# A change to a kernel

A Trainium2 kernel in Tile. Each change is traced through the code before it is run; then its result is given, and at the end why.

## The inputs

From the reference program:

~~~python
D_MODEL = 1024
BATCH = 1
SEQ = 512
DEPTH = 2
DEC_BATCH = 8
DEC_SEQ = 4
PAST_LEN = 2048
PAGE_SIZE = 128
HEAD_DIM = 64
N_MIXERS = 2
N_A_LAYERS = (DEPTH + 1) // 2
N_B_LAYERS = DEPTH // 2
WINDOWS = (128, 512, 2048)
DILATIONS = (1, 4, 16)
N_GROUPS = 3
GROUP_HEADS = 4
A_HEADS = N_GROUPS * GROUP_HEADS
A_KEYS = WINDOWS[0] // DILATIONS[0] + 1
A_QKV = 3 * A_HEADS * HEAD_DIM
A_OUT = GROUP_HEADS * HEAD_DIM
Q_BLOCK = 128
N_MEM = 256
MEM_HEADS = 4
MEM_W = MEM_HEADS * HEAD_DIM
RWKV_W = 3 * D_MODEL // 4
RWKV_HEADS = RWKV_W // HEAD_DIM
LORA_DECAY = 64
LORA_A = 64
C_SHIFT = 3 * RWKV_W + LORA_DECAY + LORA_A
GN_EPS = 64e-5
A_GATE = A_OUT + MEM_W
A_IN = A_QKV + MEM_W + A_GATE
B_GATE = RWKV_W + MEM_W
B_IN = C_SHIFT + MEM_W + B_GATE
N_BUCKETS = 32
MAX_DISTANCE = WINDOWS[-1]
RMS_EPS = 1e-6
NEG_INF = -1e30
SCALE = HEAD_DIM ** -0.5
kernel_name = "hybrid_dilated_rwkv7_memory_decoder_step"
~~~

The reference program's inputs, by name, type and shape:

~~~text
x_prompt: float32 [1, 512, 1024]
x_sample: float32 [8, 4, 1024]
mem_prompt: float32 [1, 256, 1024]
cache_mem_kv: float32 [2, 8, 256, 2, 4, 64]
cache_win0: float32 [1, 8, 128, 2, 4, 64]
cache_win1: float32 [1, 8, 512, 2, 4, 64]
cache_win2: float32 [1, 8, 2048, 2, 4, 64]
state_wkv: float32 [1, 8, 12, 64, 64]
state_shift: float32 [1, 8, 2432]
norm_pre: float32 [2, 1024]
norm_post: float32 [2, 1024]
norm_mem: float32 [2, 1024]
w_mem_kv: float32 [2, 1024, 512]
rel_bias: float32 [32, 12]
w_in_a: float32 [1, 1024, 3072]
w_out_a: float32 [1, 512, 1024]
w_in_b: float32 [1, 1024, 3712]
w_out_b: float32 [1, 1024, 1024]
rwkv_mu: float32 [1, 2432]
rwkv_w0: float32 [1, 768]
rwkv_w_up: float32 [1, 64, 768]
rwkv_a0: float32 [1, 768]
rwkv_a_up: float32 [1, 64, 768]
rwkv_k_k: float32 [1, 768]
rwkv_k_a: float32 [1, 768]
rwkv_r_k: float32 [1, 12, 64]
rwkv_ln_w: float32 [1, 768]
rwkv_ln_b: float32 [1, 768]
~~~

## The kernel

This version passes the check below. Parts that the changes do not touch are left out, as marked.

~~~python
import math
from contextlib import ExitStack
import numpy as np
import concourse.bass as bass
import concourse.bacc as bacc
import concourse.tile as tile
from concourse import mybir
import concourse.bass_utils as bass_utils
F32 = mybir.dt.float32
F32R = mybir.dt.float32r
AF = mybir.ActivationFunctionType
ALU = mybir.AluOpType
# ... lines 13 to 28 stand in the diff
HF = 272
HALF = (slice(0, HF), slice(HF, NT))
SCALE = 0.125
NEG = -1e30
N_BUCKETS, MAX_DISTANCE = 32, 2048
GORD = (1, 2, 0)
def _bucket(dist):
    dist = np.asarray(dist)
    exact = N_BUCKETS // 2
    d = np.maximum(dist, 1).astype(np.float32)
    large = exact + (np.log(d / np.float32(exact)) / np.float32(math.log(MAX_DISTANCE / exact))
                     * np.float32(N_BUCKETS - exact)).astype(np.int32)
    return np.where(dist < exact, dist, np.minimum(large, N_BUCKETS - 1))
def _constants():
    c = {}
    c["ident"] = np.eye(128, dtype=np.float32)
    c["flip"] = np.ascontiguousarray(np.eye(128, dtype=np.float32)[::-1])
    ohp = np.zeros((33, 9, 256), np.float32)
    for m in range(9):
        for x in range(255):
# ... lines 49 to 51 left out
            elif m == 7:
# ... lines 53 to 62 left out
    for t in range(4):
        for j, dil in enumerate((4, 16)):
# ... lines 65 to 74 left out
        for j, g in enumerate(GORD):
            for t2 in range(4):
                ok = t2 <= t if g == 0 else t2 == t
                for b in range(8):
                    col = 1152 + j * 32 + t2 * 8 + b
                    if ok:
                        ohs[_bucket((1, 4, 16)[g] * (t - t2)), t, col] = 1.0
                    bad[:, t, col] = 1.0
                    if ok:
                        bad[b, t, col] = 0.0
# ... lines 85 to 103 left out
    st, tt = np.arange(64)[:, None], np.arange(64)[None, :]
    c["mk"] = np.tile(np.concatenate([st < tt, st <= tt], 1).astype(np.float32), (2, 1))
    st, tt = np.arange(32)[:, None], np.arange(32)[None, :]
    mk = np.concatenate([st < tt, st <= tt], 1).astype(np.float32)
    same = np.tile(st // 4 == tt // 4, (1, 2))
    c["mks"] = np.tile(mk * same, (4, 1))
# ... lines 110 to 120 left out
PV = {}
# ... lines 122 to 124 left out
    PV[_name] = slice(_n, _n + _w)
    _n += _w
NPV = _n
class Ctx:
    pass
def _device(tc, I, O):
    nc = tc.nc
    es = ExitStack()
    def pool(stack, name, bufs=1, space=None, side=None):
# ... lines 134 to 146 left out
    def ps_t(name):
        return psum[0].tile([128, 512], F32, tag="t", bufs=2, name=name)
    def ps_q(name):
        return psum[0].tile([128, 512], F32, tag="q" if p1s else "t", bufs=1 if p1s else 2, name=name)
# ... lines 151 to 154 left out
    def ps_c(tag, name, bufs=1):
        return psum[0].tile([128, 512], F32, tag=tag, bufs=bufs, name=name)
    p0 = ExitStack()
    psum[0] = pool(p0, "ps0", 1, PSUM)
    ident = pc.tile([128, 128], F32, name="ident")
    pv = pc.tile([128, NPV], F32, name="pv")
# ... lines 161 to 163 left out
    mhalf = pc.tile([128, 1], F32, name="mhalf")
    nc.vector.memset(ones, 1.0)
    nc.vector.memset(mhalf, -0.5)
    def vec(name, j):
        s = PV[name]
        return pv[:, s.start + j:s.start + j + 1]
    def split_piece(src, name, hl=None, lo_eng=nc.gpsimd):
        raw = pw.tile([128, 512], F32, tag="raw", bufs=RAWB, name=f"raw_{name}")
        nc.sync.dma_start(raw, src)
        if hl is None:
            hi = pw.tile([128, 512], F32R, tag="hi", bufs=HB, name=f"hi_{name}")
            lo = pw.tile([128, 512], F32R, tag="lo", bufs=HB, name=f"lo_{name}")
        else:
            hi, lo = hl
# ... lines 178 to 180 left out
    def split_w(src, name, hl=None):
# ... lines 182 to 186 left out
    def mm3(ps, w, k0, xh, xl, nk, n):
        for kt in range(nk):
            hi, lo = w[(k0 + kt) // 4]
# ... lines 190 to 196 left out
    def rstd_of(acc, n, bank, name, out=None):
        nb = (n + 127) // 128
        rv = pn.tile([128, 2, 3], F32, tag="rv", name=f"rv_{name}")
# ... lines 200 to 206 left out
        rvx = pn.tile([128, 3, 128], F32, tag="rvx", bufs=1, name=f"rvx_{name}")
        nc.scalar.copy(rvx[:, 0:nb], rv[:, 1, 0:nb, None].to_broadcast([128, nb, 128]))
        ps = bank(f"rs_{name}")
# ... lines 210 to 220 left out
    def memory_in(l, pm, hl=None):
# ... lines 222 to 224 left out
        sq = []
# ... lines 226 to 243 left out
    def memory_kv(l, mh, ml, pm, kvpool):
        kT[l] = kvpool.tile([128, 2, 256], F32, name=f"mkT{l}")
        vM[l] = kvpool.tile([128, 2, 256], F32, name=f"mvM{l}")
        for mt in range(4):
# ... lines 248 to 250 left out
            if mt < 2:
                dst = kT[l][:, mt, :]
            else:
                dst = pm.tile([128, 256], F32, tag="mvT", bufs=2, name=f"mvT{l}{mt}")
# ... lines 255 to 271 left out
    kn = pl.tile([128, 3, 2, 32], F32, name="kn")
# ... lines 273 to 279 left out
        ps = [ps_mm(f"{name}h{h}") for h in range(2)]
        for i, (hi, lo) in enumerate(w):
# ... lines 282 to 289 left out
    with ExitStack() as pro:
        pm = pool(pro, "x", 1)
        for h in range(2):
            x = [pm.tile([128, 4, HF], F32, name=f"x{h}{i}") for i in range(2)]
            sq = []
            for i in range(2):
# ... lines 296 to 303 left out
                sq.append(pm.tile([128, 4, HF], F32, tag="sq", bufs=2, name=f"sq{h}{i}"))
# ... lines 305 to 347 left out
        pt = ps_t(f"vt{g}{f}")
# ... lines 349 to 353 left out
        pt = ps_t(f"vn{g}{f}")
# ... lines 355 to 357 left out
    def cross(l, qm, o, o0, pcache, pool):
        for f in range(2):
            for qb in range(4):
                n = f"x{l}{f}{qb}"
                if l:
                    S = [ps_t(f"S{n}{hh}") for hh in range(2)]
                else:
                    S = ps_s(f"S{n}")
                    S = [S[:, 0:512], S[:, 512:1024]]
# ... lines 367 to 370 left out
                P = pool.tile([128, 2, 256], F32, tag="xP", name=f"P{n}")
# ... lines 372 to 400 left out
        for bg in range(2):
            n = f"y{l}{bg}"
            S = (ps_t if l else ps_s)(f"S{n}")
# ... lines 404 to 413 left out
            P = pool.tile([128, 2, 256], F32, tag="xP", name=f"P{n}")[:, 0]
# ... lines 415 to 459 left out
    with ExitStack() as pro:
# ... lines 461 to 466 left out
        bv = pm.tile([4, 9 * 256], F32, name="bv")
# ... lines 468 to 510 left out
    def attention(f, pat):
        q, k = [qkv[0, g, f] for g in range(3)], [qkv[1, g, f] for g in range(3)]
        for c in range(4):
            po = ps_o(f"o{f}{c}")
            for hh in range(2):
# ... lines 516 to 518 left out
                S = ps_s(f"S{n}")
# ... lines 520 to 522 left out
                P = pat.tile([128, 768], F32, tag="P", bufs=2, name=f"P{n}")
# ... lines 524 to 534 left out
                for j in range(6):
                    dst = pa4[:, j * 128:j * 128 + 128] if j < 4 else pa2[:, j * 128 - 512:j * 128 - 384]
# ... lines 537 to 546 left out
    pss = ExitStack()
    pst = pool(pss, "st", 1, side="right")
    sP = [pst.tile([128, 1248], F32, name=f"sP{bg}") for bg in range(2)]
    def sample_keys(bg):
        for j in range(2):
            kc = [cc(f"kc{bg}{j}{b4}").rearrange("p (f r) -> p f r", f=2) for b4 in range(4)]
# ... lines 553 to 563 left out
        pt = ps_c("so", f"sA{bg}2")
# ... lines 565 to 569 left out
    def sample_softmax(bg):
        P = sP[bg]
        pt = ps_c("so", f"sC{bg}")
# ... lines 573 to 580 left out
        nc.scalar.activation(P, P, AF.Exp, bias=m1[:, 0:1], scale=1.0, accum_out=m1[:, 1:2])
# ... lines 582 to 584 left out
    def sample_turn(bg):
        P = sP[bg]
# ... lines 587 to 592 left out
        pt = ps_c("so", f"spn{bg}")
# ... lines 594 to 618 left out
        pt = ps_c("so", f"osel{bg}")
# ... lines 620 to 648 left out
        def evac(h, ps, j=j):
# ... lines 650 to 659 left out
    def squares(acc, src, mt, name):
        sq = po_.tile([128, HF], F32, tag="sqo", bufs=4, name=f"sqo{name}")
# ... lines 662 to 666 left out
    def product(h, mt):
# ... lines 668 to 670 left out
        hi, lo = wo[mt]
        ps = ps_mm(f"o0{mt}{h}")
# ... lines 673 to 676 left out
        nc.vector.tensor_scalar(z[h][:, mt], ps[:, :HF], vec("post0", mt), None, ALU.mult)
        return late
    def post(h, kt):
        xr = po_.tile([128, HF], F32, tag="xr", bufs=3, name=f"xr0{h}{kt}")
        nc.sync.dma_start(xr, I["x"][h][:, kt])
        nc.vector.tensor_tensor(z[h][:, kt], z[h][:, kt], rp[h], ALU.mult)
        (nc.vector if kt % 8 in RADD else nc.gpsimd).tensor_tensor(z[h][:, kt], z[h][:, kt], xr, ALU.add)
        nc.scalar.activation(xg[h][0][:, kt], z[h][:, kt], AF.Copy, scale=vec("pre1", kt))
        nc.vector.scalar_tensor_tensor(xg[h][1][:, kt], z[h][:, kt], vec("pre1", kt),
                                       xg[h][0][:, kt].bitcast(F32), ALU.mult, ALU.subtract)
# ... lines 687 to 698 left out
    rp[0] = rstd_of(acc[0], HF, ps_q, "p00")
# ... lines 700 to 712 left out
    rp[1] = rstd_of(acc[1], HF, ps_q, "p01")
# ... lines 714 to 719 left out
    late = [lambda h=h, acc=acc[h]: rstd_of(acc, HF, ps_q, f"x1{h}", rs[1][h]) for h in range(2)]
    pos.close()
    pbs.close()
    p0.close()
    p1 = ExitStack()
    otag[0] = "y"
    p1s.append(1)
    psum[0] = pool(p1, "ps1", 1, PSUM)
    rw = pool(p1, "rw", 1)
    mk = rw.tile([128, 128], F32, name="mk")
    mks = rw.tile([128, 64], F32, name="mks")
    smask = rw.tile([128, 8], F32, name="smask")
    bd1 = rw.tile([128, 128], F32, name="bd1")
    ind2 = rw.tile([128, 2], F32, name="ind2")
    hv = rw.tile([128, 4, 6], F32, name="hv")
    shout = rw.tile([128, 19, 9], F32, name="shout")
    for t, n in ((mk, "mk"), (mks, "mks"), (smask, "smask"), (bd1, "bd1"), (ind2, "ind2")):
        nc.sync.dma_start(t, I[n])
    nc.vector.tensor_scalar(hv[:, 0], pv[:, PV["w0"]], 0.5, None, ALU.mult)
# ... lines 739 to 744 stand in the diff
    pp = pool(pr, "prep", 1)
    sh0 = pp.tile([128, 19, 8], F32, name="sh0")
    scanm = pp.tile([128, NT], F32, name="scanm")
    lora = pp.tile([128, NT], F32, name="lora")
# ... lines 749 to 755 stand in the diff
        nc.gpsimd.memset(C[:, 0:1], 0.0)
        nc.gpsimd.tensor_copy(S[:, :, 0], sh0[:, m])
        def evac(h, ps):
            if late:
                late.pop(0)()
            if h == 0:
                nc.vector.tensor_tensor(C[:, 1:273], ps[:, :HF], rs[1][0], ALU.mult)
            else:
                nc.vector.tensor_tensor(C[:, 273:513], ps[:, :240], rs[1][1][:, 0:240], ALU.mult)
                nc.vector.tensor_tensor(S[:, :, 1:5], ps[:, 240:272].rearrange("p (b t) -> p b t", t=4),
                                        rs[1][1][:, 240:272].rearrange("p (b t) -> p b t", t=4), ALU.mult)
# ... lines 767 to 778 stand in the diff
        def evac(h, ps):
            s = uj[:, HALF[h]]
            if j >= 8:
                nc.vector.tensor_tensor(s, ps[:, :HF], rs[1][h], ALU.mult)
                return
            gt = pn.tile([128, HF], F32, tag="gt", name=f"gt1{j}{h}")
            nc.vector.scalar_tensor_tensor(s, ps[:, :HF], 0.5, rs[1][h], ALU.mult, ALU.mult)
            nc.scalar.activation(gt, s, AF.Tanh)
            nc.vector.scalar_tensor_tensor(s, gt, 1.0, s, ALU.add, ALU.mult)
# ... lines 788 to 924 stand in the diff
        Q0, Q1 = [slice(64 * hh, 64 * hh + 32) for hh in range(2)], [slice(64 * hh + 32, 64 * hh + 64) for hh in range(2)]
        d1 = pdr.tile([2, 32, 34, 32], F32, tag="d1", bufs=2, name=f"d1{g}")
        d2 = pdr.tile([2, 34, 32, 32], F32, tag="d2", bufs=2, name=f"d2{g}")
        TT = rw.tile([68, 32, 32], F32, tag="TT", bufs=1, name=f"TT{g}")
        N_ = SA[:, 0].rearrange("p j (c b t) -> p (j c) b t", b=2, t=32)
        for hh in range(2):
            for b, Q in enumerate((Q0, Q1)):
                nc.sync.dma_start(d1[hh][:, 16 * b:16 * b + 16], N_[Q[hh], :, b])
            nc.sync.dma_start(d1[hh][:, 32:34], SAs[Q0[hh]])
        for hh in range(2):
            nc.sync.dma_start(TT[34 * hh:34 * hh + 34], d1[hh].rearrange("s u t -> u s t"))
        nc.vector.memset(TT.rearrange("p s t -> p (s t)")[:, 0:1024:33], 1.0)
        for s in range(1, 31):
            w = 31 - s
            pd = rw.tile([68, 256], F32, tag="pd", bufs=1, name=f"pd{g}{s}")
            pd = pd[:, 0:s * w].rearrange("p (j t) -> p j t", t=w)
            nc.vector.tensor_tensor(pd, TT[:, s:s + 1, s + 1:32].to_broadcast([68, s, w]),
                                    TT[:, 0:s, s:s + 1].to_broadcast([68, s, w]), ALU.mult)
            nc.vector.tensor_tensor(TT[:, 0:s, s + 1:32], TT[:, 0:s, s + 1:32], pd, ALU.add)
        nc.sync.dma_start(d2.rearrange("h u j t -> (h u) j t"), TT)
        for hh in range(2):
            for b, Q in enumerate((Q0, Q1)):
                nc.sync.dma_start(N_[Q[hh], :, b], d2[hh, 16 * b:16 * b + 16].rearrange("u j t -> j u t"))
            nc.sync.dma_start(SAs[Q0[hh]], d2[hh, 32:34].rearrange("u j t -> j u t"))
        X = rw.tile([128, 16, 32], F32, tag="zx", bufs=2, name=f"X{g}")
        both = (nc.vector.tensor_copy, nc.scalar.copy)
        for step in range(3):
            pt = ps_q(f"X{g}{step}")
            for u in range(16):
                for hh in range(2):
                    cs = slice(32 * u, 32 * u + 32)
                    a, b = Q0[hh], Q1[hh]
                    if step == 0:
                        nc.tensor.matmul(pt[a, cs], N_[a, u, 0], ident[a, a], start=True, stop=True)
                    elif step == 1:
                        nc.tensor.matmul(pt[b, cs], N_[a, u, 1], X[a, u], start=True, stop=True)
                    else:
                        nc.tensor.matmul(pt[a, cs], X[b, u], N_[b, u, 1], start=True, stop=True)
            for hh in range(2):
# ... lines 964 to 976 stand in the diff
                for hh, r in enumerate(H2):
                    o_ = r if wide else Q0[hh]
                    w = 32 if wide else 64
                    nc.tensor.matmul(pt[o_, w * j:w * j + w], lhs[rows[hh], j], rhs[rows[hh], j], start=True, stop=True)
            if wide:
                nc.vector.tensor_copy(dst, pt[:, 0:64].rearrange("p (j t) -> p j t", j=2))
# ... lines 983 to 991 stand in the diff
        def norm(yps, n, name, out):
            st = rw.tile([128, 4, 8], F32, tag="gst", bufs=2, name=f"gst{g}{name}")
            y = rw.tile([128, 8, 64], F32, tag="yc", bufs=1, name=f"yc{g}{name}")[:, 0:n]
            y2 = rw.tile([128, 8, 64], F32, tag="zx", bufs=2, name=f"y2{g}{name}")[:, 0:n]
            yps = yps[:, 0:n * 64].rearrange("p (c v) -> p c v", v=64)
            nc.vector.tensor_reduce(st[:, 0, 0:n], yps, AX.X, ALU.add)
            nc.vector.scalar_tensor_tensor(y, st[:, 0, 0:n, None].to_broadcast([128, n, 64]), -1.0 / 64, yps,
                                           ALU.mult, ALU.add)
            nc.scalar.activation(y2, y, AF.Square)
            nc.vector.tensor_reduce(st[:, 1, 0:n], y2, AX.X, ALU.add)
            nc.vector.tensor_scalar(st[:, 2, 0:n], st[:, 1, 0:n], 1.0 / 64, 64e-5, ALU.mult, ALU.add)
            nc.gpsimd.tensor_tensor(st[:, 3, 0:n], st[:, 2, 0:n], mhalf.to_broadcast([128, n]), ALU.pow)
            nc.vector.tensor_tensor(y, y, st[:, 3, 0:n, None].to_broadcast([128, n, 64]), ALU.mult)
            pt = ps_q(f"gn{g}{name}")
            for c in range(n):
                for r in H2:
                    nc.tensor.matmul(pt[r, c * 64:c * 64 + 64], y[r, c, :], ident[r, r], start=True, stop=True)
            out(pt)
        def add_affine(p, src, cols, shape):
            o_ = bvs[p][:, cols]
# ... lines 1012 to 1017 stand in the diff
            S0 = rw.tile([128, 8, 64], F32, tag="S0", bufs=1, name=f"S0{n}")
            nc.sync.dma_start(S0, I["wkv"][p])
            pz = ps_q(f"z{n}")
            for x, Q in enumerate((Q0, Q1)):
                for hh, r in enumerate(H2):
                    nc.tensor.matmul(pz[Q[hh], :], AR[r, j, x, SM], S0[r].rearrange("p b v -> p (b v)"), start=True, stop=True)
            zt = rw.tile([128, 8, 64], F32, tag="zx", bufs=2, name=f"zt{n}")
            nc.vector.tensor_tensor(zt, pz.rearrange("p (b v) -> p b v", b=8),
                                    smask[:, :, None].to_broadcast([128, 8, 64]), ALU.mult)
            zr = rw.tile([128, 64], F32, tag="zr", bufs=2, name=f"zr{n}")
            zrs[j] = zr
            nc.vector.tensor_reduce(zr, zt.rearrange("p b v -> p v b"), AX.X, ALU.add)
            nc.gpsimd.tensor_tensor(S0, S0, DT[:, j, 8:16, None].to_broadcast([128, 8, 64]), ALU.mult)
            for hh in range(2):
                r0 = Q0[hh]
                nc.vector.tensor_tensor(UVs[r0, j], UVs[r0, j], zr[r0], ALU.add)
            UX = rw.tile([128, 8, 64], F32, tag="zx", bufs=2, name=f"UX{n}")
            nc.gpsimd.tensor_tensor(UX, UVs[:, j, None, :].to_broadcast([128, 8, 64]),
                                    smask[:, :, None].to_broadcast([128, 8, 64]), ALU.mult)
            pst = ps_q(f"st{n}")
            for r in H2:
                nc.tensor.matmul(pst[r, :], BKs[r, j], UX[r].rearrange("p b v -> p (b v)"), start=True, stop=True)
            nc.vector.tensor_tensor(S0, pst.rearrange("p (b v) -> p b v", b=8), S0, ALU.add)
            nc.sync.dma_start(O["wkv_s"][p], S0)
        def sample_y():
            yps = ps_q(f"ys{g}")
            for k in range(2):
                for q in QO:
                    hh, j = q // 2, q % 2
                    r, r1, rq = H2[hh], Q1[hh], slice(32 * q, 32 * q + 32)
                    if k == 0:
                        nc.tensor.matmul(yps[rq, 0:64], SRs[r, j], UVs[r, j], start=True, stop=False)
                    else:
                        nc.tensor.matmul(yps[rq, 0:64], ident[r1, r1], zrs[j][r1], start=False, stop=True)
            def out(pt):
# ... lines 1053 to 1058 stand in the diff
        def y_of(c, St):
            nonlocal yps
            a, b = [ab for ab in YB[g] if ab[0] <= c < ab[1]][0]
            if c == a:
                yps = ps_c("y", f"y{g}_{c}")
            for j in range(2):
                cs = slice(((c - a) * 2 + j) * 64, ((c - a) * 2 + j) * 64 + 64)
                for k in range(0 if c else 1, 3):
                    for r in H2:
                        lhs = AR[r, j, 1, CH[c]] if k == 0 else SR[r, 2 - k, j, CH[c]]
                        rhs = St[r, j] if k == 0 else UV[r, 2 - k, j, CH[c]]
                        nc.tensor.matmul(yps[r, cs], lhs, rhs, start=k == (0 if c else 1), stop=k == 2)
            if c == b - 1:
                def out(pt):
                    pt = pt[:, 0:(b - a) * 128].rearrange("p (c j t) -> p c j t", j=2, t=64)
                    for j in range(2):
                        add_affine(2 * g + j, pt[:, :, j], slice(64 * a, 64 * b), True)
                norm(yps, 2 * (b - a), f"{a}", out)
        for c in range(8):
            n = f"{g}_{c}"
            pz, pst = (t[:, (c % 4) * 128:(c % 4) * 128 + 128] for t in (zt, stt))
            for j in range(2):
                for r in H2:
                    nc.tensor.matmul(pst[r, 64 * j:64 * j + 64], BK[r, j, 1, CH[c]], UV[r, 1, j, CH[c]],
                                     start=j == 0, stop=False)
            if c:
                for j in range(2):
                    for r in H2:
                        nc.tensor.matmul(pz[r, 64 * j:64 * j + 64], AR[r, j, 0, CH[c]], St[r, j], start=True, stop=True)
                u = UV[:, 0, :, CH[c]]
                nc.vector.tensor_tensor(u, pz.rearrange("p (j v) -> p j v", j=2), u, ALU.add)
                Sd = rw.tile([128, 2, 64], F32, tag="Sd", bufs=2, name=f"Sd{n}")
                nc.gpsimd.tensor_tensor(Sd, St, DT[:, :, c:c + 1].to_broadcast([128, 2, 64]), ALU.mult)
            for j in range(2):
                for r in H2:
                    nc.tensor.matmul(pst[r, 64 * j:64 * j + 64], BK[r, j, 0, CH[c]], UV[r, 0, j, CH[c]],
                                     start=False, stop=j == 1)
            Sn = rw.tile([128, 2, 64], F32, tag="St", bufs=4, name=f"St{n}")
            sn = pst.rearrange("p (j v) -> p j v", j=2)
            if c:
                nc.vector.tensor_tensor(Sn, sn, Sd, ALU.add)
# ... lines 1100 to 1128 stand in the diff
    om1 = pxx.tile([128, 2, NT], F32, name="om1")
    kT[1] = pxx.tile([128, 2, 256], F32, name="mkT1r")
    vM[1] = pxx.tile([128, 2, 256], F32, name="mvM1r")
    nc.sync.dma_start(kT[1], mkd[0])
    nc.sync.dma_start(vM[1], mkd[1])
    nc.sync.dma_start(qm1, ud[8:10].rearrange("j p n -> p j n"))
    cross(1, qm1, om1, 0, pxx, pxx)
    h1 = xg_tiles("h1")
    def gated(j, hs=(0, 1)):
        if 0 in hs:
            us[j] = rw.tile([128, NT], F32, tag="u", bufs=2, name=f"ug{j}")
            nc.sync.dma_start(us[j], ud[j])
        for h in hs:
            uj = us[j][:, HALF[h]]
            if j >= 6:
                nc.vector.tensor_tensor(uj, uj, om1[:, j - 6, HALF[h]], ALU.mult)
            elif j >= 2:
                nc.vector.scalar_tensor_tensor(uj, bvs[j][:, HALF[h]], vec("lnb", j), uj, ALU.add, ALU.mult)
            nc.scalar.copy(h1[h][0][:, j], uj)
            nc.gpsimd.tensor_tensor(h1[h][1][:, j], uj, h1[h][0][:, j].bitcast(F32), ALU.subtract)
# ... lines 1149 to 1151 left out
    z = [rw.tile([128, 8, HF], F32, tag=t, bufs=2, name=f"z1{t}") for t in ("AR", "BK")]
    w2h = rw.tile([128, 4, 512], F32R, tag="UV", bufs=2, name="w2h")
    w2l = rw.tile([128, 4, 512], F32R, tag="SR", bufs=2, name="w2l")
    for m in range(4):
        split_piece(I["w_out_b"][8 + m], f"o1c{m}", (w2h[:, m], w2l[:, m]))
        wb = split_piece(I["w_out_b"][12 + m], f"o1b{m}")
        for i in range(2):
            mt = 2 * m + i
            wa = split_piece(I["w_out_b"][mt], f"o1a{mt}")
            for h in range(2):
                ps = ps_mm(f"o1{mt}{h}")
                for k, kt in enumerate((0, 1, 2, 3, 6, 7)):
                    hi, lo = wa if k < 4 else wb
                    a = k * 128 if k < 4 else (2 * i + k - 4) * 128
                    mm1(ps, hi[:, a:a + 128], lo[:, a:a + 128], h1[h][0][:, kt, :], h1[h][1][:, kt, :], HF, k == 0, k == 5)
                (nc.scalar.copy if h else nc.vector.tensor_copy)(z[h][:, mt], ps[:, :HF])
    xrs = [rw.tile([128, 8, HF], F32, tag=t, bufs=2, name=f"xr1{t}") for t in ("AR", "BK")]
    for h in range(2):
# ... lines 1170 to 1172 left out
        acc = ps_c("z" if h else "st", f"ssz1{h}")
        late = []
        for mt in range(8):
# ... lines 1176 to 1180 left out
            nc.vector.tensor_tensor(z[h][:, mt], z[h][:, mt], ps[:, :HF], ALU.add)
            sq = pxx.tile([128, HF], F32, tag="sqo", bufs=3, name=f"sqo1{mt}{h}")
            nc.scalar.activation(sq, z[h][:, mt], AF.Square)
            late.append((sq, mt))
            if mt:
                sq, m = late.pop(0)
                add_squares(acc, sq, HF, m == 0, False)
        add_squares(acc, late[0][0], HF, False, True)
        rp = rstd_of(acc, HF, ps_t, f"p1{h}")
        for kt in range(8):
            nc.vector.scalar_tensor_tensor(z[h][:, kt], z[h][:, kt], vec("post1", kt), rp, ALU.mult, ALU.mult)
# ... lines 1192 to 1197 left out
_OUT = {
# ... lines 1199 to 1207 left out
def _wtiles(w):
    K, M = w.shape
    return w.reshape(K // 128, 128, M // 128, 128).transpose(2, 1, 0, 3).reshape(M // 128, 128, K)
def kernel(**inputs):
    a = {k: np.asarray(v) for k, v in inputs.items()}
    I = dict(_CONST)
# ... lines 1214 to 1254 left out
    G = {n: np.asarray(r[f"out_{n}"]) for n in _OUT}
    global DBG
    DBG = G
    mk = G["memkv"].reshape(2, 512, 256).transpose(0, 2, 1).reshape(2, 1, 256, 2, 4, 64)
# ... lines 1259 to 1268 left out
~~~

## The check

Each version is built for the chip and then run in the instruction-level simulator with its race detector on. The run must end, and the outputs must be finite and agree with the reference within bounds. A version can fail by a data race, a semaphore race, a deadlock, NaN or inf, wrong values, a read of memory that it has not written, or a refusal by the build. The simulator fills memory that was never written with NaN and refuses most reads of bytes that still belong to an earlier tile. Tile gives a tile its slot at its first write; tiles of one tag take their slots in the order in which the code first writes them, while other ready work may be reordered; a deadlock over slots is found when the kernel is built.

## Change 1, to the kernel above

~~~diff
--- before.py
+++ after.py
@@ -13,16 +13,16 @@
 AX = mybir.AxisListType
 PSUM = bass.MemoryType.PSUM
 DRAM = bass.MemoryType.DRAM
-TMPB = 7
+TMPB = 8
 RAWB = 2
 PD = 2
 RADD = (0, 3, 6)
-GORDER = (8, 9, 0, 1, 2, 3, 6, 7, 4, 5)
-FILL = (1, 1, 0, 0)
+GORDER = (0, 1, 8, 9, 2, 3, 6, 7, 4, 5)
+COLB = 5
+PLAN = """D0 K0 G R0 G V0 D1 K1 G S0 R1 G V1 S1 C0 D2 K2 G R2 G V2 C0 C0 P0 C0 C0 P0 C0 C0 P0 C0 C0 C0 D3 K3 S2 G R3 G V3 S3 C1 D4 K4 R4 V4 C1 C1 P1 C1 C1 P1 C1 C1 P1 C1 C1 C1 D5 K5 S4 R5 V5 S5 C2 C2 C2 P2 C2 C2 P2 C2 C2 P2 C2 C2 C2"""
 HB = 2
 KB = 4
 CCB = 5
-SAMP = (1, 2, 4)
 YB = (((0, 4), (4, 8)),) * 2 + (((0, 4), (4, 6), (6, 8)),)
 QO = (0, 2, 1, 3)
 NT = 544
@@ -739,6 +739,8 @@
     nc.vector.tensor_scalar(hv[:, 1], pv[:, PV["a0"]], 0.5, None, ALU.mult)
     nc.vector.tensor_scalar(hv[:, 2], pv[:, PV["ka"]], 0.5, None, ALU.mult)
     nc.vector.tensor_scalar(hv[:, 3], pv[:, PV["ka"]], -0.5, 1.0, ALU.mult, ALU.add)
+    mu1 = rw.tile([128, 19], F32, name="mu1")
+    nc.vector.tensor_scalar(mu1, pv[:, PV["mu"]], -1.0, 1.0, ALU.mult, ALU.add)
     CD = -0.5 * math.exp(-0.5)
     bvs = []
     pr = ExitStack()
@@ -749,7 +751,9 @@
     for t, n in ((sh0, "sh0"), (scanm, "scanm")):
         nc.sync.dma_start(t, I[n])
     def tmp(name):
-        return pp.tile([128, 553], F32, tag="tmp", bufs=TMPB, name=name)
+        return pp.tile([128, NT], F32, tag="tmp", bufs=TMPB, name=name)
+    def col(name):
+        return pp.tile([128, NT], F32, tag="col", bufs=COLB, name=name)
     def column(m, out):
         C = pp.tile([128, 553], F32, tag="C", bufs=2, name=f"C{m}")
         S = C[:, 513:553].rearrange("p (b t) -> p b t", t=5)
@@ -767,12 +771,11 @@
         proj(I["w_in_b"][m], f"b{m}", evac)
         nc.gpsimd.tensor_copy(shout[:, m, 0:1], C[:, 512:513])
         nc.gpsimd.tensor_copy(shout[:, m, 1:9], S[:, :, 4])
-        d = tmp(f"d{m}")
-        nc.gpsimd.tensor_tensor(d[:, 0:552], C[:, 0:552], C[:, 1:553], ALU.subtract)
-        nc.vector.scalar_tensor_tensor(out[:, 0:512], d[:, 0:512], vec("mu", m), C[:, 1:513], ALU.mult, ALU.add)
-        nc.vector.scalar_tensor_tensor(out[:, 512:544].rearrange("p (b t) -> p b t", t=4),
-                                       d[:, 513:553].rearrange("p (b t) -> p b t", t=5)[:, :, 0:4], vec("mu", m),
-                                       S[:, :, 1:5], ALU.mult, ALU.add)
+        so = out[:, 512:544].rearrange("p (b t) -> p b t", t=4)
+        nc.scalar.activation(out[:, 0:512], C[:, 1:513], AF.Copy, scale=mu1[:, m:m + 1])
+        nc.scalar.activation(so, S[:, :, 1:5], AF.Copy, scale=mu1[:, m:m + 1])
+        nc.vector.scalar_tensor_tensor(out[:, 0:512], C[:, 0:512], vec("mu", m), out[:, 0:512], ALU.mult, ALU.add)
+        nc.vector.scalar_tensor_tensor(so, S[:, :, 0:4], vec("mu", m), so, ALU.mult, ALU.add)
     ud = pdr.tile([10, 128, NT], F32, name="ud")
     def gate(j):
         uj = rw.tile([128, NT], F32, tag="u", bufs=2, name=f"u1{j}")
@@ -788,137 +791,150 @@
         proj(I["w_in_b"][21 + j if j < 8 else 11 + j], f"b1{j}_", evac)
         nc.sync.dma_start(ud[j], uj)
     left = list(GORDER)
-    def fill(n):
-        for _ in range(n):
-            if left:
-                gate(left.pop(0))
     column(18, lora)
-    fill(FILL[-1])
     nc.scalar.activation(lora[0:64], lora[0:64], AF.Tanh)
     H2 = (slice(0, 64), slice(64, 128))
     CH = [slice(64 * c, 64 * c + 64) for c in range(8)]
     SM = slice(512, NT)
-    def prep(g, st):
-        st.AR = rw.tile([128, 2, 2, NT], F32, tag="AR", bufs=2, name=f"AR{g}")
-        st.BK = rw.tile([128, 2, 2, NT], F32, tag="BK", bufs=2, name=f"BK{g}")
-        st.SA = rw.tile([128, 2, 2, 512], F32, tag="SA", bufs=1, name=f"SA{g}")
-        st.SR = rw.tile([128, 2, 2, 512], F32, tag="SR", bufs=2, name=f"SR{g}")
-        st.UV = rw.tile([128, 2, 2, 512], F32, tag="UV", bufs=2, name=f"UV{g}")
-        st.BKs = rw.tile([128, 2, 64], F32, tag="BKs", bufs=2, name=f"BKs{g}")
-        st.UVs = rw.tile([128, 2, 64], F32, tag="UVs", bufs=2, name=f"UVs{g}")
-        st.SAs = rw.tile([128, 2, 32], F32, tag="SAs", bufs=2, name=f"SAs{g}")
-        st.SRs = rw.tile([128, 2, 32], F32, tag="SRs", bufs=2, name=f"SRs{g}")
-        st.DT = rw.tile([128, 2, 16], F32, tag="DT", bufs=2, name=f"DT{g}")
-        AR, BK, SA, SR, UV, DT = st.AR, st.BK, st.SA, st.SR, st.UV, st.DT
-        for j in range(2):
-            p = 2 * g + j
-            n = f"{p}"
-            A_, R_ = AR[:, j, 0], AR[:, j, 1]
-            B_, K_ = BK[:, j, 0], BK[:, j, 1]
-            tw, ta = tmp(f"tw{n}")[:, :NT], tmp(f"ta{n}")[:, :NT]
-            wl = pp.tile([128, 128], F32, tag="wl", bufs=2, name=f"wl{n}")
-            nc.sync.dma_start(wl, I["wl"][p])
-            for k, (dst, hb) in enumerate(((tw, 0), (ta, 1))):
-                r = slice(64 * k, 64 * k + 64)
-                for h in range(2):
-                    ps = ps_t(f"lo{n}{k}{h}")
-                    nc.tensor.matmul(ps[:, :HF], wl[r, :], lora[r, HALF[h]], start=True, stop=True)
-                    nc.scalar.activation(dst[:, HALF[h]], ps[:, :HF], AF.Tanh, bias=hv[:, hb, p:p + 1], scale=0.5)
-            L, Lx = tmp(f"L{n}")[:, :NT], tmp(f"Lx{n}")[:, :NT]
-            nc.vector.tensor_scalar(tw, tw, CD, CD, ALU.mult, ALU.add)
-            nc.vector.tensor_tensor_scan(L, scanm, tw, 0.0, ALU.mult, ALU.add)
-            nc.gpsimd.tensor_tensor(Lx, L, tw, ALU.subtract)
-            nc.scalar.activation(R_, L, AF.Exp)
-            nc.scalar.activation(A_, Lx, AF.Exp)
-            nc.scalar.activation(B_, L, AF.Exp, scale=-1.0)
-            nc.gpsimd.tensor_copy(DT[:, j, 0:8], R_[:, 63:512:64])
-            nc.gpsimd.tensor_copy(DT[:, j, 8:16], R_[:, 515:NT:4])
-            xk = tmp(f"xk{n}")[:, :NT]
-            column(6 + p, xk)
-            fill(FILL[g])
-            kk, sq, kf = tmp(f"kk{n}")[:, :NT], tmp(f"sq{n}")[:, :NT], tmp(f"kf{n}")[:, :NT]
-            nc.scalar.activation(kk, xk, AF.Copy, scale=vec("kk", p))
-            nc.scalar.activation(sq, xk, AF.Square, scale=vec("kk", p))
-            pss = ps_t(f"kn{n}")
-            for t in range(5):
-                w = 128 if t < 4 else 32
-                nc.tensor.matmul(pss[0:w, 2 * t:2 * t + 2], sq[:, t * 128:t * 128 + w], ind2, start=True, stop=True)
-            rv = pp.tile([128, 2, 10], F32, tag="rv", bufs=2, name=f"rv{n}")
-            nc.vector.memset(rv[:, 0, 8:10], 1.0)
-            nc.vector.tensor_scalar(rv[:, 0, 0:8], pss[:, 0:8], 1e-24, None, ALU.max)
-            nc.vector.tensor_scalar(rv[0:32, 0, 8:10], pss[0:32, 8:10], 1e-24, None, ALU.max)
-            nc.gpsimd.tensor_tensor(rv[:, 1], rv[:, 0], mhalf.to_broadcast([128, 10]), ALU.pow)
-            rvx = pp.tile([128, 10, 64], F32, tag="rvx", bufs=1, name=f"rvx{n}")
-            nc.scalar.copy(rvx, rv[:, 1, :, None].to_broadcast([128, 10, 64]))
-            rvx = rvx.rearrange("p t f -> p (t f)")
-            pb1, pb2 = ps_t(f"kb{n}"), ps_t(f"kc{n}")
-            for t in range(5):
-                w = 128 if t < 4 else 32
-                dst = pb1[:, t * 128:t * 128 + 128] if t < 4 else pb2[:, 0:32]
-                nc.tensor.matmul(dst, rvx[0:w, t * 128:t * 128 + 128], ident[0:w, 0:w],
-                                 start=True, stop=True)
-            nc.vector.tensor_scalar(kf, ta, hv[:, 2, p:p + 1], hv[:, 3, p:p + 1], ALU.mult, ALU.add)
-            nc.gpsimd.tensor_tensor(kf, xk, kf, ALU.mult)
-            nc.vector.tensor_tensor(kk[:, 0:512], kk[:, 0:512], pb1, ALU.mult)
-            nc.vector.tensor_tensor(kk[:, 512:544], kk[:, 512:544], pb2[:, 0:32], ALU.mult)
-            nc.vector.scalar_tensor_tensor(ta, ta, 1.0, kk, ALU.add, ALU.mult)
-            nc.vector.tensor_tensor(K_, kf, B_, ALU.mult)
-            nc.vector.scalar_tensor_tensor(B_, ta, 0.5, B_, ALU.mult, ALU.mult)
-            nc.vector.scalar_tensor_tensor(A_, kk, -1.0, A_, ALU.mult, ALU.mult)
-            xr = tmp(f"xr{n}")[:, :NT]
-            column(p, xr)
-            fill(FILL[g])
-            nc.vector.tensor_tensor(R_, xr, R_, ALU.mult)
-            nc.vector.scalar_tensor_tensor(xr, xr, vec("rk", p), kf, ALU.mult, ALU.mult)
-            xv = tmp(f"xv{n}")[:, :NT]
-            column(12 + p, xv)
-            fill(FILL[g])
-            bv = rw.tile([128, NT], F32, tag="bv", bufs=4, name=f"bv{n}")
-            bvs.append(bv)
+    sts, qs = [Ctx() for _ in range(3)], [Ctx() for _ in range(6)]
+    def decay(p):
+        g, j, n, st, q = p // 2, p % 2, f"{p}", sts[p // 2], qs[p]
+        if j == 0:
+            st.AR = rw.tile([128, 2, 2, NT], F32, tag="AR", bufs=2, name=f"AR{g}")
+            st.BK = rw.tile([128, 2, 2, NT], F32, tag="BK", bufs=2, name=f"BK{g}")
+            st.DT = rw.tile([128, 2, 16], F32, tag="DT", bufs=2, name=f"DT{g}")
+        AR, BK, DT = st.AR, st.BK, st.DT
+        A_, R_ = AR[:, j, 0], AR[:, j, 1]
+        B_, K_ = BK[:, j, 0], BK[:, j, 1]
+        tw, ta, L, Lx = (tmp(f"{x}{n}") for x in ("tw", "ta", "L", "Lx"))
+        q.tw, q.ta, q.L, q.Lx = tw, ta, L, Lx
+        wl = pp.tile([128, 128], F32, tag="wl", bufs=2, name=f"wl{n}")
+        nc.sync.dma_start(wl, I["wl"][p])
+        for k, (dst, hb) in enumerate(((tw, 0), (ta, 1))):
+            r = slice(64 * k, 64 * k + 64)
             for h in range(2):
-                ps = ps_t(f"bo{n}{h}")
-                nc.tensor.matmul(ps[:, :HF], bd1, xr[:, HALF[h]], start=True, stop=True)
-                nc.vector.tensor_tensor(bv[:, HALF[h]], ps[:, :HF], xv[:, HALF[h]], ALU.mult)
-            def by_token(src0, src1, dst, dsts, name):
-                for x, src in enumerate((src0, src1)):
-                    pt = ps_t(f"{name}{n}{x}")
-                    for cs in CH:
-                        for r in H2:
-                            nc.tensor.matmul(pt[r, cs], src[r, cs], ident[r, r], start=True, stop=True)
-                    nc.scalar.copy(dst(x), pt)
-                pt = ps_t(f"{name}{n}s")
-                for x, src in enumerate((src0, src1)):
-                    for hh, r in enumerate(H2):
-                        q = 64 * hh + 32 * x
-                        nc.tensor.matmul(pt[q:q + 32, 0:64], src[r, SM], ident[r, r], start=True, stop=True)
-                nc.scalar.copy(dsts, pt[:, 0:64])
-            by_token(A_, xv, lambda x: UV[:, x, j], st.UVs[:, j], "av")
-            for c in range(0, 8, 2):
-                pt = ps_t(f"sc{n}{c}")
-                for i in range(2):
-                    for x in range(2):
-                        for r in H2:
-                            a = (2 * i + x) * 128
-                            nc.tensor.matmul(pt[r, a:a + 128], BK[r, j, x, CH[c + i]], AR[r, j, :, CH[c + i]],
-                                             start=True, stop=True)
-                pt = pt.rearrange("p (c x k t) -> p x c k t", x=2, k=2, t=64)
-                for dst, k in ((SA, 0), (SR, 1)):
-                    nc.vector.tensor_tensor(dst[:, :, j, 64 * c:64 * c + 128].rearrange("p x (c t) -> p x c t", c=2),
-                                            pt[:, :, :, k], mk[:, None, None, 64 * k:64 * k + 64].to_broadcast([128, 2, 2, 64]),
-                                            ALU.mult)
-            pt = ps_t(f"sc{n}s")
-            for x in range(2):
+                ps = ps_t(f"lo{n}{k}{h}")
+                nc.tensor.matmul(ps[:, :HF], wl[r, :], lora[r, HALF[h]], start=True, stop=True)
+                nc.scalar.activation(dst[:, HALF[h]], ps[:, :HF], AF.Tanh, bias=hv[:, hb, p:p + 1], scale=0.5)
+        nc.vector.tensor_scalar(tw, tw, CD, CD, ALU.mult, ALU.add)
+        nc.vector.tensor_tensor_scan(L, scanm, tw, 0.0, ALU.mult, ALU.add)
+        nc.gpsimd.tensor_tensor(Lx, L, tw, ALU.subtract)
+        nc.scalar.activation(R_, L, AF.Exp)
+        nc.scalar.activation(A_, Lx, AF.Exp)
+        nc.scalar.activation(B_, L, AF.Exp, scale=-1.0)
+        nc.gpsimd.tensor_copy(DT[:, j, 0:8], R_[:, 63:512:64])
+        nc.gpsimd.tensor_copy(DT[:, j, 8:16], R_[:, 515:NT:4])
+    def keys(p):
+        g, j, n, st, q = p // 2, p % 2, f"{p}", sts[p // 2], qs[p]
+        AR, BK, DT = st.AR, st.BK, st.DT
+        A_, R_ = AR[:, j, 0], AR[:, j, 1]
+        B_, K_ = BK[:, j, 0], BK[:, j, 1]
+        xk = q.xk = col(f"xk{n}")
+        column(6 + p, xk)
+        kk, sq, kf, ta = q.tw, q.L, q.Lx, q.ta
+        nc.scalar.activation(kk, xk, AF.Copy, scale=vec("kk", p))
+        nc.scalar.activation(sq, xk, AF.Square, scale=vec("kk", p))
+        pss = ps_t(f"kn{n}")
+        for t in range(5):
+            w = 128 if t < 4 else 32
+            nc.tensor.matmul(pss[0:w, 2 * t:2 * t + 2], sq[:, t * 128:t * 128 + w], ind2, start=True, stop=True)
+        rv = pp.tile([128, 2, 10], F32, tag="rv", bufs=2, name=f"rv{n}")
+        nc.vector.memset(rv[:, 0, 8:10], 1.0)
+        nc.vector.tensor_scalar(rv[:, 0, 0:8], pss[:, 0:8], 1e-24, None, ALU.max)
+        nc.vector.tensor_scalar(rv[0:32, 0, 8:10], pss[0:32, 8:10], 1e-24, None, ALU.max)
+        nc.gpsimd.tensor_tensor(rv[:, 1], rv[:, 0], mhalf.to_broadcast([128, 10]), ALU.pow)
+        rvx = pp.tile([128, 10, 64], F32, tag="rvx", bufs=1, name=f"rvx{n}")
+        nc.scalar.copy(rvx, rv[:, 1, :, None].to_broadcast([128, 10, 64]))
+        rvx = rvx.rearrange("p t f -> p (t f)")
+        pb1, pb2 = ps_t(f"kb{n}"), ps_t(f"kc{n}")
+        for t in range(5):
+            w = 128 if t < 4 else 32
+            dst = pb1[:, t * 128:t * 128 + 128] if t < 4 else pb2[:, 0:32]
+            nc.tensor.matmul(dst, rvx[0:w, t * 128:t * 128 + 128], ident[0:w, 0:w],
+                             start=True, stop=True)
+        nc.vector.tensor_scalar(kf, ta, hv[:, 2, p:p + 1], hv[:, 3, p:p + 1], ALU.mult, ALU.add)
+        nc.gpsimd.tensor_tensor(kf, xk, kf, ALU.mult)
+        nc.vector.tensor_tensor(kk[:, 0:512], kk[:, 0:512], pb1, ALU.mult)
+        nc.vector.tensor_tensor(kk[:, 512:544], kk[:, 512:544], pb2[:, 0:32], ALU.mult)
+        nc.vector.scalar_tensor_tensor(ta, ta, 1.0, kk, ALU.add, ALU.mult)
+        nc.vector.tensor_tensor(K_, kf, B_, ALU.mult)
+        nc.vector.scalar_tensor_tensor(B_, ta, 0.5, B_, ALU.mult, ALU.mult)
+        nc.vector.scalar_tensor_tensor(A_, kk, -1.0, A_, ALU.mult, ALU.mult)
+    def receptance(p):
+        g, j, n, st, q = p // 2, p % 2, f"{p}", sts[p // 2], qs[p]
+        AR, BK, DT = st.AR, st.BK, st.DT
+        A_, R_ = AR[:, j, 0], AR[:, j, 1]
+        B_, K_ = BK[:, j, 0], BK[:, j, 1]
+        xr = q.xr = col(f"xr{n}")
+        column(p, xr)
+        nc.vector.tensor_tensor(R_, xr, R_, ALU.mult)
+        nc.vector.scalar_tensor_tensor(xr, xr, vec("rk", p), q.Lx, ALU.mult, ALU.mult)
+    def values(p):
+        g, j, n, st, q = p // 2, p % 2, f"{p}", sts[p // 2], qs[p]
+        q.xv = col(f"xv{n}")
+        column(12 + p, q.xv)
+        bv = rw.tile([128, NT], F32, tag="bv", bufs=4, name=f"bv{n}")
+        bvs.append(bv)
+        xr, xv = q.xr, q.xv
+        for h in range(2):
+            ps = ps_t(f"bo{n}{h}")
+            nc.tensor.matmul(ps[:, :HF], bd1, xr[:, HALF[h]], start=True, stop=True)
+            nc.vector.tensor_tensor(bv[:, HALF[h]], ps[:, :HF], xv[:, HALF[h]], ALU.mult)
+    def scores(p):
+        g, j, n, st, q = p // 2, p % 2, f"{p}", sts[p // 2], qs[p]
+        if j == 0:
+            st.SA = rw.tile([128, 2, 2, 512], F32, tag="SA", bufs=1, name=f"SA{g}")
+            st.SR = rw.tile([128, 2, 2, 512], F32, tag="SR", bufs=2, name=f"SR{g}")
+            st.UV = rw.tile([128, 2, 2, 512], F32, tag="UV", bufs=2, name=f"UV{g}")
+            st.BKs = rw.tile([128, 2, 64], F32, tag="BKs", bufs=2, name=f"BKs{g}")
+            st.UVs = rw.tile([128, 2, 64], F32, tag="UVs", bufs=2, name=f"UVs{g}")
+            st.SAs = rw.tile([128, 2, 32], F32, tag="SAs", bufs=2, name=f"SAs{g}")
+            st.SRs = rw.tile([128, 2, 32], F32, tag="SRs", bufs=2, name=f"SRs{g}")
+        AR, BK, DT = st.AR, st.BK, st.DT
+        A_, R_ = AR[:, j, 0], AR[:, j, 1]
+        B_, K_ = BK[:, j, 0], BK[:, j, 1]
+        xv = q.xv
+        UV, SA, SR = st.UV, st.SA, st.SR
+        def by_token(src0, src1, dst, dsts, name):
+            for x, src in enumerate((src0, src1)):
+                pt = ps_t(f"{name}{n}{x}")
+                for cs in CH:
+                    for r in H2:
+                        nc.tensor.matmul(pt[r, cs], src[r, cs], ident[r, r], start=True, stop=True)
+                nc.scalar.copy(dst(x), pt)
+            pt = ps_t(f"{name}{n}s")
+            for x, src in enumerate((src0, src1)):
                 for hh, r in enumerate(H2):
                     q = 64 * hh + 32 * x
-                    nc.tensor.matmul(pt[q:q + 32, 0:64], BK[r, j, x, SM], AR[r, j, :, SM], start=True, stop=True)
-            for dst, k in ((st.SAs, 0), (st.SRs, 1)):
-                nc.vector.tensor_tensor(dst[:, j], pt[:, 32 * k:32 * k + 32], mks[:, 32 * k:32 * k + 32], ALU.mult)
-            for x in range(2):
-                bs = BK[:, j, x, 0:512].rearrange("p (c t) -> p c t", t=64)
-                (nc.gpsimd if x else nc.vector).tensor_tensor(bs, bs, DT[:, j, 0:8, None].to_broadcast([128, 8, 64]), ALU.mult)
-            bs = BK[:, j, :, SM].rearrange("p k (b t) -> p k b t", t=4)
-            nc.gpsimd.tensor_tensor(bs, bs, DT[:, j, None, 8:16, None].to_broadcast([128, 2, 8, 4]), ALU.mult)
-            by_token(B_, K_, lambda x: BK[:, j, x, 0:512], st.BKs[:, j], "bk")
+                    nc.tensor.matmul(pt[q:q + 32, 0:64], src[r, SM], ident[r, r], start=True, stop=True)
+            nc.scalar.copy(dsts, pt[:, 0:64])
+        by_token(A_, xv, lambda x: UV[:, x, j], st.UVs[:, j], "av")
+        for c in range(0, 8, 2):
+            pt = ps_t(f"sc{n}{c}")
+            for i in range(2):
+                for x in range(2):
+                    for r in H2:
+                        a = (2 * i + x) * 128
+                        nc.tensor.matmul(pt[r, a:a + 128], BK[r, j, x, CH[c + i]], AR[r, j, :, CH[c + i]],
+                                         start=True, stop=True)
+            pt = pt.rearrange("p (c x k t) -> p x c k t", x=2, k=2, t=64)
+            for dst, k in ((SA, 0), (SR, 1)):
+                nc.vector.tensor_tensor(dst[:, :, j, 64 * c:64 * c + 128].rearrange("p x (c t) -> p x c t", c=2),
+                                        pt[:, :, :, k], mk[:, None, None, 64 * k:64 * k + 64].to_broadcast([128, 2, 2, 64]),
+                                        ALU.mult)
+        pt = ps_t(f"sc{n}s")
+        for x in range(2):
+            for hh, r in enumerate(H2):
+                q = 64 * hh + 32 * x
+                nc.tensor.matmul(pt[q:q + 32, 0:64], BK[r, j, x, SM], AR[r, j, :, SM], start=True, stop=True)
+        for dst, k in ((st.SAs, 0), (st.SRs, 1)):
+            nc.vector.tensor_tensor(dst[:, j], pt[:, 32 * k:32 * k + 32], mks[:, 32 * k:32 * k + 32], ALU.mult)
+        for x in range(2):
+            bs = BK[:, j, x, 0:512].rearrange("p (c t) -> p c t", t=64)
+            (nc.gpsimd if x else nc.vector).tensor_tensor(bs, bs, DT[:, j, 0:8, None].to_broadcast([128, 8, 64]), ALU.mult)
+        bs = BK[:, j, :, SM].rearrange("p k (b t) -> p k b t", t=4)
+        nc.gpsimd.tensor_tensor(bs, bs, DT[:, j, None, 8:16, None].to_broadcast([128, 2, 8, 4]), ALU.mult)
+        by_token(B_, K_, lambda x: BK[:, j, x, 0:512], st.BKs[:, j], "bk")
     def recur(g, st):
         AR, BK, SA, SR, UV, DT = st.AR, st.BK, st.SA, st.SR, st.UV, st.DT
         BKs, UVs, SAs, SRs = st.BKs, st.UVs, st.SAs, st.SRs
@@ -964,13 +980,13 @@
                 a, b = Q0[hh], Q1[hh]
                 src, dst = (a, X[a]) if step == 0 else (b, X[b]) if step == 1 else (a, N_[a, :, 1])
                 both[hh](dst, pt[src].rearrange("p (u t) -> p u t", t=32))
-        def pair_product(name, lhs, rhs, dst, eng):
+        def pair_product(name, lhs, rhs, dst, eng, tags):
             for j in range(2):
-                pt = ps_q(f"{name}{g}{j}")
+                pt = ps_c(tags[j], f"{name}{g}{j}")
                 for cs in CH:
                     for r in H2:
                         nc.tensor.matmul(pt[r, cs], lhs(j)[r, cs], rhs(j)[r, cs], start=True, stop=True)
-                eng(dst(j), pt)
+                eng[j](dst(j), pt)
         def sample_product(name, lhs, rhs, rows, wide, dst):
             pt = ps_q(f"{name}{g}s")
             for j in range(2):
@@ -983,9 +999,9 @@
             else:
                 for hh in range(2):
                     both[hh](dst[Q0[hh]], pt[Q0[hh], 0:128].rearrange("p (j t) -> p j t", j=2))
-        pair_product("w", lambda j: UV[:, 0, j], lambda j: SA[:, 0, j], lambda j: AR[:, j, 0, 0:512], nc.vector.tensor_copy)
-        pair_product("q", lambda j: SA[:, 1, j], lambda j: UV[:, 1, j], lambda j: UV[:, 0, j], nc.scalar.copy)
-        pair_product("v", lambda j: SA[:, 0, j], lambda j: UV[:, 0, j], lambda j: UV[:, 0, j], nc.scalar.copy)
+        pair_product("w", lambda j: UV[:, 0, j], lambda j: SA[:, 0, j], lambda j: AR[:, j, 0, 0:512], both, "qz")
+        pair_product("q", lambda j: SA[:, 1, j], lambda j: UV[:, 1, j], lambda j: UV[:, 0, j], both, ("st", "y"))
+        pair_product("v", lambda j: SA[:, 0, j], lambda j: UV[:, 0, j], lambda j: UV[:, 0, j], both, "qz")
         sample_product("w", UVs, SAs, Q0, True, AR[:, :, 0, SM])
         sample_product("q", SAs, UVs, Q1, False, UVs)
         sample_product("v", SAs, UVs, Q0, False, UVs)
@@ -1012,6 +1028,7 @@
             o_ = o_.rearrange("p (c t) -> p c t", t=64) if shape else o_
             nc.vector.scalar_tensor_tensor(o_, src, vec("lnw", p), o_, ALU.mult, ALU.add)
         zrs = {}
+        st.sample = lambda x: sample(x) if x < 2 else sample_y()
         def sample(j):
             p = 2 * g + j
             n = f"s{p}"
@@ -1053,6 +1070,7 @@
                 for j in range(2):
                     add_affine(2 * g + j, pt[:, 32 * j:32 * j + 32], SM, False)
             norm(yps, 1, "s", out)
+        yield
         St = rw.tile([128, 2, 64], F32, tag="St", bufs=4, name=f"St{g}i")
         zt, stt = ps_c("z", f"z{g}"), ps_c("st", f"st{g}")
         yps = None
@@ -1100,29 +1118,35 @@
                 y_of(c - 1, Sp)
             else:
                 nc.vector.tensor_copy(Sn, sn)
-            if c == SAMP[0]:
-                sample(0)
-            if c == SAMP[1]:
-                sample(1)
-            if c == SAMP[2]:
-                sample_y()
             Sp, St = St, Sn
+            yield
         y_of(7, Sp)
         nc.sync.dma_start(O["wkv_p"][g], St)
         if g == 0:
             for j in range(2):
-                uj = rw.tile([128, NT], F32, tag="u", bufs=2, name=f"ue{j}")
-                nc.sync.dma_start(uj, ud[j])
-                nc.vector.scalar_tensor_tensor(uj, bvs[j], vec("lnb", j), uj, ALU.add, ALU.mult)
-                nc.sync.dma_start(ud[j], uj)
-    sts = [Ctx() for _ in range(3)]
-    for g in range(3):
-        prep(g, sts[g])
-        if g == 2:
-            nc.sync.dma_start(O["shift"], shout)
-            pr.close()
-        recur(g, sts[g])
-    fill(10)
+                for h in range(2):
+                    uj = rw.tile([128, HF], F32, tag="ue", bufs=2, name=f"ue{j}{h}")
+                    nc.sync.dma_start(uj, ud[j][:, HALF[h]])
+                    nc.vector.scalar_tensor_tensor(uj, bvs[j][:, HALF[h]], vec("lnb", j), uj, ALU.add, ALU.mult)
+                    nc.sync.dma_start(ud[j][:, HALF[h]], uj)
+        yield
+    chain, part = [recur(g, sts[g]) for g in range(3)], [0, 0, 0]
+    for token in PLAN.split():
+        k, i = token[0], int(token[1:] or 0)
+        if k in "DKRVS":
+            dict(D=decay, K=keys, R=receptance, V=values, S=scores)[k](i)
+            if token == "S5":
+                nc.sync.dma_start(O["shift"], shout)
+                pr.close()
+        elif k == "G":
+            gate(left.pop(0))
+        elif k == "C":
+            next(chain[i])
+        elif k == "P":
+            sts[i].sample(part[i])
+            part[i] += 1
+    while left:
+        gate(left.pop(0))
     pxs = ExitStack()
     pxx = pool(pxs, "cross1", 1)
     qm1 = pxx.tile([128, 2, NT], F32, name="qm1")
~~~

### Trace

1. The hunks in order.
   - Constants: `TMPB` 7→8, `COLB = 5`, new `GORDER`, and a `PLAN` string in place of `FILL` and `SAMP`.
   - A new `mu1` [128,19] in `rw`.
   - `tmp` narrows from 553 to `NT`, and a `col` tag with 5 slots appears.
   - `column` replaces the GpSimd difference by two ScalarE copies and two VectorE updates.
   - `prep` splits into `decay`, `keys`, `receptance`, `values` and `scores`, with state in `sts` and `qs`.
   - `pair_product` takes PSUM tags q/z, st/y, q/z and two engines.
   - `recur` becomes a generator and exports `st.sample`.
   - The group 0 tail uses a new tag `ue` in halves.
   - The driver interprets `PLAN`.

2. Is `mu1` full and right? `C_SHIFT` = 3·768+128 = 2432 = 19·128, and `vec("mu", m)` is indexed up to 18, so `pv[:, PV["mu"]]` has 19 columns. It holds 1−mu, written by VectorE before `column(18, lora)`. All operands are fp32 SBUF, and the scale is a [128,1] pointer, which ScalarE takes.

3. Does `column` compute the same value? Old: (C[i]−C[i+1])·mu + C[i+1]. New: C[i+1]·(1−mu), then `C[:, 0:512]`·mu + `out`. These are equal up to rounding. C[:,0] comes from the memset, C[:,1:513] from both `evac` halves (1:273 and 273:513), S[:,:,0] from `sh0`, and S[:,:,1:5] from `evac`. The sample part writes out[:,512:544] as 8×4 from S columns 1:5, then adds columns 0:4. All 544 columns of `out` are written before its first read, and the in-place operand has an identical pattern. `late` still pops twice inside column 18, so `rs[1][0]` and `rs[1][1]` exist before use.

4. Does `tmp` deadlock with 8 slots? Each `decay` takes tw, ta, L, Lx in first-write order. The last readers are `keys(p)` for tw/ta/L and `receptance(p)` for Lx (`q.Lx` as kf). D0 and D1 fill slots 1–8. D2 needs the slots of D0, and R0 stands before it. D3 needs D1, and R1 is earlier. D4 needs D2, and R2 is earlier. D5 needs D3, and R3 is earlier. No first write precedes a needed release.

5. Are the aliases in `keys` safe? `kk, sq, kf, ta = q.tw, q.L, q.Lx, q.ta`. tw is last read by `Lx = L - tw`. L is read by that and by `R_` and `B_` Exp. Lx is read by `A_` Exp. All are traced in `decay`, before `keys` overwrites them. They are one tile each, so Tile orders the write after the reads. `rk` multiplies xr by kf through `q.Lx`, the same value as before.

6. Does `col` deadlock with 5 slots? First-write order: xk0 xr0 xv0 xk1 xr1 | xv1 xk2 xr2 xv2 xk3 xr3 xv3 xk4 xr4 xv4 xk5 xr5 xv5. It is enough for each tile that the one five earlier is released before it.
   - xv1←xk0 (K0 done), xk2←xr0 (V0 done), xr2←xv0 (S0 precedes R2), xv2←xk1.
   - xk3←xr1 (V1), xr3←xv1 (S1), xv3←xk2, xk4←xr2 (V2).
   - xr4←xv2: its last reader is S2, which stands after K3 and before R4.
   - xv4←xk3, xk5←xr3 (V3), xr5←xv3 (S3), xv5←xk4.

   Every release lies earlier in the plan.

7. The group tiles. AR/BK/DT (2 slots) are created at D0, D2, D4. D4 stands after the tenth C0, so group 0 is finished. SA (1 slot) is created at S0, S2, S4: S2 follows all C0, and S4 follows all C1. SR, UV, BKs, UVs, SAs and SRs follow the same points. `bv` (4 slots): V4 needs bv0, whose last reader is the group 0 tail in the tenth C0, earlier. V5 needs bv1, likewise. bv2 to bv5 survive for `gated`.

8. Do the generator counts match? `recur` yields once after setup, eight times in the loop, and once after the tail: ten. C0: 1+2+2+2+3 = 10. C1: the same. C2: 3+2+2+3 = 10. No StopIteration arises, and each tail runs. The first next reads `st.SA` and the rest after S1, S3 and S5, so the attributes exist. P tokens fall after chunks 1, 3 and 5, three per group, with `part` 0, 1, 2. By then `sample`, `sample_y` and `zrs` are bound in the closure.

9. Is a name clobbered? In `scores`, `q` is rebound to an integer, but `xv = q.xv` is taken before that, and `by_token` has its own local `q`. `j` is never rebound, so the lambdas over `UV[:, x, j]` and `BK[:, j, x, 0:512]` keep their index. `yps` in `y_of` is nonlocal to its own generator instance.

10. `pair_product` tiles. "w": q, z. "q": st, y. "v": q, z. Each is one bank, drained by VectorE for j=0 and ScalarE for j=1. Could the z or st tile collide with the persistent `zt` and `stt`? Those are created after the yield and first written in chunks 0 and 1, after the setup tiles were read. The next group's setup comes after the tenth C of the previous group. Tag y is likewise free, because `y_of(7)` is in that tenth step. No bank is read by two engines at once here, since j=0 and j=1 lie in different tiles. Group data flow is per j, so w then q then v keeps its order on UV[:,0,j].

11. `sample` between chunks uses tag q, whose users inside `sample`, `norm` and `sample_y` are traced one after another. D/K/R/V/S between chunks use `ps_t` and `proj` banks. The open accumulation in `pst` starts and stops inside one chunk, so no foreign start flag lands in its bank.

12. The `ue` tail reads `ud[0]` and `ud[1]`. `GORDER` begins 0, 1, and the first two G tokens stand after K0 and R0, so both rows are written. Each half is loaded, updated and stored. `bvs[0]` has its affine parts from `y_of` and the third P0, both earlier. Eight G tokens run, and `while left` issues gates 4 and 5 before `gated` reads them; 8 and 9 are issued before `cross`.

13. `pr.close()` comes at S5. C2, P2 and the last gates touch `rw`, `pn` and PSUM, with no `tmp`, `col`, `lora` or `C` tile. `shout` has all 19 columns by V5.

14. Space: `tmp` grows 15484→17408, `col` adds 10880, `ue` 2176 and `mu1` 76, about 15 KB per partition. The visible `rw` tags come to about 113.7 KB and `prep` to about 41.4 KB. The held activations, if four [8,272] tiles, take 34.8 KB, and the weight pieces with `HB` and `RAWB` of 2 take 12.3 KB: about 202 KB. The Trainium skill's SBUF page leaves about 208 KiB (212992 bytes). The rest of `pn` and `pc` is in left-out lines, so the total cannot be closed; nothing printed puts it over.

15. Forecast. No ordering, slot, index or value fault follows from the printed lines. The riskiest new access is xr4 taking xv2's slot, closed by S2 standing before R4 in `PLAN`. The residual doubt is the SBUF total of step 14. The version is expected to pass.

Verdict before the run: it passes the check (chance of passing: 80 in 100).

### Result

The version passed the check.

## Why change 1 passed

A near version produced NaN or inf:

~~~text
NonfiniteError: ud_4189 has 34816 nan elements, 100%
~~~

From that version to this one:

~~~diff
--- before.py
+++ after.py
@@ -20,6 +20,5 @@
 GORDER = (0, 1, 8, 9, 2, 3, 6, 7, 4, 5)
 COLB = 5
-PLAN = """D0 K0 R0 V0 D1 K1 S0 R1 V1 S1 C0 D2 K2 R2 V2 C0 C0 P0 C0 C0 P0 C0 C0 P0 C0 C0 C0 D3 K3 S2 R3 V3 S3 C1
-D4 K4 R4 V4 C1 C1 P1 C1 C1 P1 C1 C1 P1 C1 C1 C1 D5 K5 S4 R5 V5 S5 C2 C2 C2 P2 C2 C2 P2 C2 C2 P2 C2 C2 C2"""
+PLAN = """D0 K0 G R0 G V0 D1 K1 G S0 R1 G V1 S1 C0 D2 K2 G R2 G V2 C0 C0 P0 C0 C0 P0 C0 C0 P0 C0 C0 C0 D3 K3 S2 G R3 G V3 S3 C1 D4 K4 R4 V4 C1 C1 P1 C1 C1 P1 C1 C1 P1 C1 C1 C1 D5 K5 S4 R5 V5 S5 C2 C2 C2 P2 C2 C2 P2 C2 C2 P2 C2 C2 C2"""
 HB = 2
 KB = 4
~~~

The change could most easily break through `ud`, a DRAM tile that `gate(j)` fills with `nc.sync.dma_start(ud[j], uj)`. The group 0 tail now runs inside the tenth `C0` and loads `ud[j][:, HALF[h]]` for rows 0 and 1. Two lines keep this right together: `GORDER = (0, 1, 8, 9, ...)` and the first two `G` tokens in `PLAN`, which stand before `R0` and `V0`. Both gates are therefore written in program order ahead of the tail, and Tile orders the loads behind the stores.

The near version has the same `GORDER` and the same tail, but no `G` token in `PLAN`. All ten gates then fall to `while left`, after every `C` token. The tail reads rows that nothing has written, which the simulator holds as NaN. The count fits: 128 × 272 = 34816, one half of one row of `ud`, all of it NaN. The message does not name the instruction, but only the tail loads `ud` in pieces of that size before the gates run. The rule is in the code's own order: Tile orders conflicting accesses as written and cannot put a later producer before an earlier reader. The NaN fill comes from the check's description.

The slot orders hold as well. `tmp` and `col` release each slot earlier in `PLAN` than its reuse, and each generator is advanced ten times for its ten yields.

On a chip. No chip run of this version is shown, and a pass in the simulator leaves that open.

The trace in hindsight. Step 12 decided it. It named the load of `ud[0]` and `ud[1]` in the `ue` tail and closed it with `GORDER` and the first two G tokens. The near version has that `GORDER` and lacks the G tokens. Step 15 ranked xr4 taking the slot of xv2 as the riskiest access instead. That one is also closed, by S2 before R4.

The result settles the open SBUF total of step 14: the build found room. Steps 2 and 3 leaned on left-out lines for the width of `PV["mu"]` and for the order in which `proj` calls `evac`. Step 14 guessed at the held activations.

To carry over. When straight-line code becomes a schedule of tokens, list for each DRAM scratch row which token writes it and which reads it, and check that the writer stands first in the plan, besides checking slot reuse and yield counts.
